# A change to a kernel

A Trainium2 kernel in raw Bass. Each change is traced through the code before it is run; then its result is given, and at the end why.

## The inputs

From the reference program:

~~~python
D_MODEL = 2048
BATCH = 1
SEQ = 256
DEPTH = 1
DEC_BATCH = 8
DEC_SEQ = 1
PAST_LEN = 1024
PAGE_SIZE = 128
A_HEADS = 8
A_DH = 128
A_W = A_HEADS * A_DH
MOBA_BLOCK = 256
MOBA_TOPK = 3
MOBA_Q_CHUNK = 32
T5_BUCKETS = 32
T5_MAX_DIST = 128
R_HEADS = 4
R_DK = 256
R_DV = 256
R_KW = R_HEADS * R_DK
R_VW = R_HEADS * R_DV
RET_CHUNK = 128
RET_ROPE_BASE = 10000.0
M_HEADS = 4
M_DH = 256
M_W = M_HEADS * M_DH
N_MEM = 256
D_FF = 5632
EPS = 1e-6
NEG_INF = -1e30
IN_SECTIONS = (A_W, A_W, A_W, R_KW, R_KW, R_VW, R_VW, M_W)
SPLIT_POINTS = tuple(int(s) for s in np.cumsum(IN_SECTIONS)[:-1])
IN_COLS = int(sum(IN_SECTIONS))
kernel_name = "hybrid_moba_retention_memory_decoder_step"
_drawn_inputs = setup_inputs
def setup_inputs(seed: int = 0) -> dict:
    key = jax.random.key(seed)
    ks = iter(jax.random.split(key, 48))
    n_pages = PAST_LEN // PAGE_SIZE
    used = DEC_BATCH * n_pages
    n_pool = used + used // 4
    def nrm(shape, scale):
        return jax.random.normal(next(ks), shape, jnp.float32) * scale
    def gain(shape):
        return 1.0 + nrm(shape, 0.05)
    page_table = jax.random.permutation(next(ks), n_pool)[:used].reshape(DEC_BATCH, n_pages).astype(jnp.int32)
    return {
        "x_prompt": nrm((BATCH, SEQ, D_MODEL), 1.0),
        "x_sample": nrm((DEC_BATCH, DEC_SEQ, D_MODEL), 1.0),
        "mem_prompt": nrm((BATCH, N_MEM, D_MODEL), 1.0),
        "cache_k": nrm((DEPTH, n_pool, PAGE_SIZE, A_HEADS, A_DH), 1.0),
        "cache_v": nrm((DEPTH, n_pool, PAGE_SIZE, A_HEADS, A_DH), 1.0),
        "cache_mem_k": nrm((DEPTH, DEC_BATCH, N_MEM, M_HEADS, M_DH), 1.0),
        "cache_mem_v": nrm((DEPTH, DEC_BATCH, N_MEM, M_HEADS, M_DH), 1.0),
        "state_ret": nrm((DEPTH, DEC_BATCH, R_HEADS, R_DK, R_DV), 0.1),
        "page_table": page_table,
        "t5_table": nrm((T5_BUCKETS, A_HEADS), 0.5),
        "ffn1_norm": gain((DEPTH, D_MODEL)),
        "ffn1_w1": nrm((DEPTH, D_MODEL, D_FF), D_MODEL ** -0.5),
        "ffn1_w3": nrm((DEPTH, D_MODEL, D_FF), D_MODEL ** -0.5),
        "ffn1_w2": nrm((DEPTH, D_FF, D_MODEL), D_FF ** -0.5),
        "mix_norm": gain((DEPTH, D_MODEL)),
        "mem_norm": gain((DEPTH, D_MODEL)),
        "w_in": nrm((DEPTH, D_MODEL, IN_COLS), D_MODEL ** -0.5),
        "w_mem_kv": nrm((DEPTH, D_MODEL, 2 * M_W), D_MODEL ** -0.5),
        "w_gate": nrm((DEPTH, D_MODEL, 3 * D_MODEL), D_MODEL ** -0.5),
        "b_gate": nrm((DEPTH, 3 * D_MODEL), 0.1),
        "w_br_moba": nrm((DEPTH, A_W, D_MODEL), A_W ** -0.5),
        "w_br_ret": nrm((DEPTH, R_VW, D_MODEL), R_VW ** -0.5),
        "w_br_mem": nrm((DEPTH, M_W, D_MODEL), M_W ** -0.5),
        "w_out": nrm((DEPTH, D_MODEL, D_MODEL), D_MODEL ** -0.5),
        "ffn2_norm": gain((DEPTH, D_MODEL)),
        "ffn2_w1": nrm((DEPTH, D_MODEL, D_FF), D_MODEL ** -0.5),
        "ffn2_w3": nrm((DEPTH, D_MODEL, D_FF), D_MODEL ** -0.5),
        "ffn2_w2": nrm((DEPTH, D_FF, D_MODEL), D_FF ** -0.5),
        "final_norm": gain((D_MODEL,)),
    }
def setup_inputs(seed=0):
    import zlib
    import numpy as np
    out = dict(_drawn_inputs(seed))
    spreads = {}
    factors = {'b_gate': 4.43, 'ffn2_norm': 3.003}
    for name, (base, spread) in spreads.items():
        noise = np.random.default_rng([zlib.crc32(name.encode()), seed]).standard_normal(out[name].shape)
        drawn = base * np.exp(spread * noise) if base else spread * noise
        out[name] = jnp.asarray(drawn.astype(out[name].dtype))
    for name, factor in factors.items():
        out[name] = (out[name] * factor).astype(out[name].dtype)
    return out
~~~

## The kernel

This version passes the check below. Parts that the changes do not touch are left out, as marked.

~~~python
import numpy as np
import concourse.bass as bass
import concourse.mybir as mybir
F32 = mybir.dt.float32
F32R = mybir.dt.float32r
I32 = mybir.dt.int32
ALU = mybir.AluOpType
ACT = mybir.ActivationFunctionType
AX = mybir.AxisListType
P = 128
D_MODEL, SEQ, DEC, PAST, PAGE = 2048, 256, 8, 1024, 128
A_HEADS, A_DH, MOBA_BLOCK, MOBA_TOPK, T5_BUCKETS, T5_MAX_DIST = 8, 128, 256, 3, 32, 128
R_HEADS, R_DK, R_DV, ROPE_BASE = 4, 256, 256, 10000.0
M_HEADS, M_DH, N_MEM = 4, 256, 256
BR_W = 1024
D_FF, EPS, NEG_INF = 5632, 1e-6, -1e30
N = SEQ + DEC
KT = D_MODEL // P
BT = BR_W // P
UK, UC = 8, 256
NPAGES = PAST // PAGE
N_BLOCKS = PAST // MOBA_BLOCK
HID = 16
FFN_BLOCKS = [(0, 16), (16, 16), (32, 12)]
B_MEM = 0
# ... lines 26 to 32 stand in the diff
B_END = B_FFN2 + FFN_BODIES
C_QA, C_QR, C_QM = 0, 3 * BR_W, 7 * BR_W
# ... lines 35 to 64 left out
def build(nc, d, o, sem, PS, block):
    base = -(-nc.sbuf_base // 64) * 64
    def at(name, shape, offset, dt=F32):
        return nc.alloc_sbuf_tensor_at(name, [P, *shape], dt, offset=base + offset)
    ROWT = N * 4
    A_X = 0
    A_H = A_X + KT * ROWT
    A_HID = A_H + 2 * KT * ROWT
    A_RAW = A_HID + 2 * HID * ROWT
    A_SPLIT = A_RAW + 4 * UK * UC * 4
    A_EV = A_SPLIT + 4 * UK * UC * 4
    A_SMALL = A_EV + 8 * ROWT
    A_MID = A_SMALL + 1856
    xT = at("xT", [KT, N], A_X)
    hH = at("hH", [KT, N], A_H, F32R)
    hL = at("hL", [KT, N], A_H + KT * ROWT, F32R)
# ... lines 81 to 85 left out
    EV = at("EV", [8, N], A_EV)
    off = A_SMALL
    def small(name, shape, dt=F32):
# ... lines 89 to 96 left out
    ptab = small("ptab", [DEC * NPAGES], I32)
# ... lines 98 to 102 left out
    MX = small("MX", [2, 2, 2])
    G_FFN1, G_MIX, G_MEM, G_FFN2, G_FINAL, G_BIAS = 0, 16, 32, 48, 64, 80
# ... lines 105 to 113 left out
    T8 = BT * ROWT
    HB = A_HID + 2 * BT * ROWT
    orH = at("orH", [BT, N], A_HID, F32R)
    orL = at("orL", [BT, N], A_HID + T8, F32R)
# ... lines 118 to 131 left out
    orS2 = at("orS2", [BT, DEC], HB + 2 * ROWT + 64 + 4096 + 8192 + 256)
    state = [at("state0", [R_HEADS, 2, R_DV], A_MID + 3 * T8),
# ... lines 134 to 158 stand in the diff
    qmS = at("qmS", [BR_W], A_MID + T8 + 16384)
    kvM = at("kvM", [4, BR_W], A_MID + T8)
# ... lines 161 to 167 stand in the diff
    t5row = at("t5row", [2 * SEQ], A_EV + 5184)
    def dec_tiles(kind, where, pages, heads):
# ... lines 170 to 182 left out
    DA = dec_tiles("A", DEC_A, NPAGES, A_HEADS)
# ... lines 184 to 190 stand in the diff
    silu_ready, prod_ready, hid_hi = sem("silu_ready"), sem("prod_ready"), sem("hid_hi")
    sig_ready, merge_step = sem("sig_ready"), sem("merge_step")
    rot_step = sem("rot_step")
# ... lines 194 to 201 stand in the diff
    stored = sem("stored")
    kept = sem("kept")
    turned, turn_out = sem("turned"), sem("turn_out")
    att_ps, att_sb, o_ps, o_sq, ms_ps, ms_ev, r_done, kd_ready, s_ps, s_out = map(sem, (
# ... lines 206 to 210 left out
    s_scaled, s_new, s_read, s_back, os_out = sem("s_scaled"), sem("s_new"), sem("s_read"), [
        sem(f"s_back{p}") for p in range(2)], sem("os_out")
    a_s, a_p, a_max, a_exp, a_norm, a_pt, a_ptc, a_o, a_hi, a_lo = map(sem, (
        "a_s", "a_p", "a_max", "a_exp", "a_norm", "a_pt", "a_ptc", "a_o", "a_hi", "a_lo"))
    bias_in = [sem(f"bias_in{p}") for p in range(2)]
# ... lines 216 to 228 stand in the diff
        turns.append((name, srcs, rows, width, dest))
# ... lines 230 to 244 left out
    def turn_samples(name, src, dest):
        for g in range(2):
            turn(name, [(src[:, 4 * g + k, SEQ:N], k) for k in range(4)], DEC, P,
                 dest[g * 512:(g + 1) * 512])
# ... lines 249 to 252 left out
    class RowDest:
        def __init__(self, t, *ix):
            self.t, self.ix = t, ix
# ... lines 256 to 267 stand in the diff
    for tt in range(2):
# ... lines 269 to 276 left out
    def turns_until(name):
        return turns_of(name)[-1][0] + 1
    def pe_turns(pe, name):
        for q, (_, srcs, rows_out, width, _) in turns_of(name):
            if q >= 2:
                pe.wait_ge(turn_out, q - 1)
            for src, block in srcs:
                n = src.shape[0]
                last = nc.tensor.transpose(PS[0:rows_out, q % 2, block * width:(block + 1) * width],
                                           src, ident[0:n, 0:n])
            last.then_inc(turned, 1)
    def act_turns(act, name):
        for q, (_, srcs, rows_out, width, dest) in turns_of(name):
            act.wait_ge(turned, q + 1)
            nc.scalar.activation(dest, PS[0:rows_out, q % 2, 0:len(srcs) * width].rearrange(
                "p (a c) -> p a c", a=len(srcs)), ACT.Copy).then_inc(turn_out, 1)
    def wait_count(eng, s, n):
        if not (isinstance(n, int) and n <= 0):
            eng.wait_ge(s, n)
    def first_apart(eng, n, body):
# ... lines 297 to 305 stand in the diff
        for c in range(2):
            for u in range(4):
                sp_unit(sp, B, c, u, W[(u % 2) * UK * P:(u % 2 + 1) * UK * P,
                                       bass.ds(col + 512 * c + UC * (u // 2), UC)])
    def sp_ffn(sp, B0, w1, w3, w2):
        B = B0
        for t0, n in FFN_BLOCKS:
# ... lines 313 to 319 left out
            nk = n // 2
            with sp.Fori(0, 2) as i:
                for c in range(2):
                    for u in range(4):
                        k0 = t0 + (u % 2) * nk
# ... lines 325 to 342 stand in the diff
            act.wait_ge(unit_used, 8 * B + 4 * c + u - 1)
        nc.scalar.activation(splitH[:, u % 2, 0:nk, :], raw[:, u, 0:nk, :], ACT.Copy).then_inc(hi_ready, 1)
    def dve_split(dve, B, c, u, nk=UK):
# ... lines 346 to 348 left out
    def split_body(split, eng, B, evac, nks=(8, 8, 8, 8), last=False):
        for c in range(2):
            split(eng, B, c, 2, nks[2])
            split(eng, B, c, 3, nks[3])
            if not (last and c == 1):
                nB, n_c = (B, 1) if c == 0 else (B + 1, 0)
                split(eng, nB, n_c, 0)
                split(eng, nB, n_c, 1)
            evac(B, c)
    def pe_unit(pe, B, c, u, rhs, tiles, n, start, stop):
        H, L = rhs
# ... lines 360 to 372 left out
    def pe_drained(pe, B):
        pe.wait_ge(set_free[0], B)
        pe.wait_ge(set_free[1], B)
    def pe_wide(pe, B, rhs, n=N, nk=UK):
        for c in range(2):
            pe_step_free(pe, B, c)
            for u in range(4):
                pe_unit(pe, B, c, u, rhs, range((u % 2) * nk, (u % 2 + 1) * nk), n, u % 2 == 0, u % 2 == 1)
    def pe_ffn(pe, B0):
        B = B0
        for _, n in FFN_BLOCKS:
# ... lines 384 to 387 left out
            pe_drained(pe, B)
# ... lines 389 to 405 stand in the diff
        def evac(B, c):
# ... lines 407 to 435 left out
        B, ups = B0, which * FFN_UPS
        on_act = split is act_split
        for blk, (_, n) in enumerate(FFN_BLOCKS):
# ... lines 439 to 454 left out
        src, n, _ = norm_args(name)
# ... lines 456 to 464 left out
        _, n, _ = norm_args(name)
# ... lines 466 to 476 left out
    def dve_norm(dve, link, name, out=None):
        src, n, g = norm_args(name)
# ... lines 479 to 632 left out
    class Kind:
        def __init__(self, name, heads, dt, et, causal, qT, kT, vtok, oH, oL, scale, q0):
            self.name, self.heads, self.dt, self.et, self.causal = name, heads, dt, et, causal
            self.qT, self.kT, self.vtok, self.oH, self.oL, self.scale = qT, kT, vtok, oH, oL, scale
# ... lines 637 to 644 stand in the diff
            if q >= 2:
                pe.wait_ge(a_p, q - 1)
# ... lines 647 to 755 left out
    class Decode:
        def __init__(self, name, pages, heads, kv, qB, t, qscr, base, scale, oT, oL):
            self.name, self.pages, self.heads, self.kv, self.qB, self.t = name, pages, heads, kv, qB, t
# ... lines 759 to 773 stand in the diff
                    n = p * K.pages + g
# ... lines 775 to 801 stand in the diff
                    ).then_inc(kv_used[s], 1)
    def dve_softmax(dve, link, K):
        t = K.t
        w = DEC * K.heads
        S, L = t["S"], t["L"]
# ... lines 807 to 811 left out
                nc.vector.tensor_copy(t["gate"][:, :, n, :], g2[:, :, n, 0, :])
            link(nc.vector.tensor_copy(t["excl"][:, :, 0, :], g2[:, :, 0, 1, :]))
            for n in range(N_BLOCKS):
                last = nc.vector.tensor_tensor(t["gate"][:, :, n, :], t["gate"][:, :, n, :], g2[:, :, n, 1, :], ALU.add)
# ... lines 816 to 823 left out
                    link(nc.vector.tensor_tensor(dst, t["gate"][:, :, m, :], t["gate"][:, :, n, :],
                                                 ALU.is_ge if m < n else ALU.is_gt))
# ... lines 826 to 865 left out
    def act_softmax(act, K):
        act.wait_ge(d_logit, K.q + 1)
        last = nc.scalar.activation(K.t["L"][:, :, :, :], K.t["L"][:, :, :, :], ACT.Exp)
        if K.name == "A":
            last = nc.scalar.activation(K.t["eo"][:, :, :], K.t["om"][:, :, :], ACT.Exp)
        last.then_inc(d_exp, 1)
    def pool_softmax(pool, K):
        pool.wait_ge(d_max, K.q + 1)
        nc.gpsimd.partition_all_reduce(K.t["mx"][:, :, :].rearrange("p b h -> p (b h)"),
                                       K.t["mp"][:, :, :].rearrange("p b h -> p (b h)"), P,
                                       bass.bass_isa.ReduceOp.max).then_inc(d_maxall, 1)
# ... lines 877 to 884 stand in the diff
                             K.t["S"][:, :, :, :].rearrange("p b g h -> p (b g h)"), start=True, stop=True
# ... lines 886 to 889 left out
    def pe_values(pe, K):
        pe.wait_ge(d_prob, K.q + 1)
        def body(i):
# ... lines 893 to 906 left out
    def dve_values(dve, K):
        s = (2 * K.pages - 1) % 4
        with dve.Fori(0, DEC // 2) as i:
            for p in range(2):
                n = K.base + DEC * K.pages + (p + 1) * K.pages - 1
# ... lines 912 to 920 stand in the diff
            link(nc.vector.tensor_tensor(t["o2"][:, :, :], vaS[:, :, :], t["eo"][:, :, :].rearrange("p b h -> p h b"),
# ... lines 922 to 928 stand in the diff
            d4 = dst[:, 4 * c:4 * c + 4, :]
            n = d4.shape[-1]
            nc.scalar.activation(d4, PS[:, 4 * c:4 * c + 4, 0:n], ACT.Copy).then_inc(set_free[c], 1)
        return evac
# ... lines 933 to 938 left out
    def rotate_evac(dve, link, dst, scale):
        def evac(B, c):
# ... lines 941 to 943 left out
            for h in range(2):
# ... lines 945 to 953 left out
                if h == 0:
# ... lines 955 to 1007 stand in the diff
            first_apart(eng, 4, body)
# ... lines 1009 to 1017 left out
    def _(sp):
# ... lines 1019 to 1023 left out
        sp.dma_start(xtok[:, :, :], d["x_prompt"].rearrange("(t p) c -> p t c", p=P)).then_inc(x_in, 16)
        sp.dma_start(stok[0:DEC, :], d["x_sample"]).then_inc(x_in, 16)
        sp_wide(sp, 0, d["w_mem_kv"], 0)
        sp_wide(sp, 1, d["w_mem_kv"], BR_W)
# ... lines 1028 to 1036 stand in the diff
        sp_ffn(sp, B_FFN2, d["ffn2_w1"], d["ffn2_w3"], d["ffn2_w2"])
        y0 = turns_of("y")[0][0]
        sp.wait_ge(turn_out, y0 + 8)
        sp.dma_start(o["y_prompt"].rearrange("(t p) c -> p t c", p=P), ytok[:, :, :]).then_inc(y_sent, 16)
# ... lines 1041 to 1044 left out
    def _(pool):
# ... lines 1046 to 1050 left out
        pool.dma_start(o["mem_v_prompt"].rearrange("(t p) c -> p t c", p=P), mvTok0[:, :, :]).then_inc(stored, 16)
        pool.dma_start(scratch["mv"].rearrange("(t p) c -> p t c", p=P), mvTok0[:, :, :]).then_inc(kept, 16)
# ... lines 1053 to 1059 stand in the diff
        pool.dma_start(decay[:, :, :], d["decay"]).then_inc(decay_in, 16)
        pool.wait_ge(turn_out, turns_until("r"))
        pool.dma_start(scratch["vr"], vrS[0:DEC, :]).then_inc(kept, 16)
# ... lines 1063 to 1069 left out
        pool.wait_ge(r_done, R_HEADS)
        pool_states(pool)
# ... lines 1072 to 1084 stand in the diff
        pool.dma_start(o["k_sample"], rows[0:DEC, 0, :]).then_inc(stored, 16)
        pool.dma_start(o["v_sample"], rows[0:DEC, 1, :]).then_inc(stored, 16)
# ... lines 1087 to 1113 stand in the diff
        pe.wait_ge(gain_in, 96)
# ... lines 1115 to 1131 left out
        pe_drained(pe, B_IN)
        pe_norm(pe, "mix")
# ... lines 1134 to 1140 stand in the diff
        pe.wait_ge(s_out, R_HEADS)
        pe_states(pe)
        pe.wait_ge(samp_sq, 1)
        for et in range(2):
            last = nc.tensor.matmul(PS[:, 5, 0:R_HEADS * DEC], ones[:, :],
# ... lines 1146 to 1154 stand in the diff
            nc.tensor.matmul(PS[:, 2, A_HEADS * g:A_HEADS * (g + 1)], bkd[0:T5_BUCKETS, g * P:(g + 1) * P],
                             t5w[0:T5_BUCKETS, :], start=True, stop=True)
        nc.tensor.matmul(PS[:, 2, 64:64 + A_HEADS], ones[0:1, :], t5w[0:1, :],
# ... lines 1158 to 1183 stand in the diff
        pe_norm(pe, "ffn2")
# ... lines 1185 to 1191 left out
    def _(act):
# ... lines 1193 to 1214 left out
        act.wait_ge(kept, 48)
        act_retention(act)
        act_states(act)
# ... lines 1218 to 1238 stand in the diff
        act.wait_ge(set_free[1], B_FFN2)
# ... lines 1240 to 1246 left out
    def _(dve):
        link = Link(dve, dve_link)
# ... lines 1249 to 1284 left out
        link(nc.vector.tensor_tensor(orS2[:, :, :], orS2[:, :, :], grT[:, :, SEQ:N], ALU.mult))
# ... lines 1286 to 1323 stand in the diff
        dve.wait_ge(set_free[1], B_FFN2)
# ... lines 1325 to 1361 left out
        PS = ctx.enter_context(nc.psum_tensor("PS", [P, 8, 512], F32))
# ... lines 1363 to 1366 left out
~~~

## The check

Each version is built for the chip and then run in the instruction-level simulator with its race detector on. The run must end, and the outputs must be finite and agree with the reference within bounds. A version can fail by a data race, a semaphore race, a deadlock, NaN or inf, wrong values, a read of memory that it has not written, or a refusal by the build. The simulator fills memory that was never written with NaN and refuses most reads of bytes that still belong to an earlier tile.

## Change 1, to the kernel above

~~~diff
--- before.py
+++ after.py
@@ -26,7 +26,7 @@
 B_FFN1 = B_MEM + 2
 FFN_BODIES = sum(n // 4 + 2 for _, n in FFN_BLOCKS)
 B_IN = B_FFN1 + FFN_BODIES
-B_IN_R, B_IN_A, B_IN_M = B_IN, B_IN + 4, B_IN + 7
+B_IN_R, B_IN_M, B_IN_A = B_IN, B_IN + 4, B_IN + 5
 B_GATE = B_IN + 8
 B_OUT = B_GATE + 12
 B_FFN2 = B_OUT + 2
@@ -134,25 +134,25 @@
              at("state1", [R_HEADS, 2, R_DV], A_MID + 4 * T8 + 8192)]
     sqb = at("sqb", [2, 2, SEQ], A_EV)
     attb = at("attb", [2, 2, SEQ], A_EV + 4096)
-    oaH = at("oaH", [BT, N], HB, F32R)
-    oaL = at("oaL", [BT, N], HB + T8, F32R)
+    oaH = at("oaH", [BT, N], A_MID + 34816, F32R)
+    oaL = at("oaL", [BT, N], A_MID + 34816 + T8, F32R)
     qaT = at("qaT", [BT, N], A_MID)
     kaT = at("kaT", [BT, N], A_MID + T8)
     vaT = at("vaT", [BT, N], A_MID + 2 * T8)
     vaTok = at("vaTok", [2, BR_W], A_MID + 3 * T8)
-    rows = at("rows", [3, BR_W], A_MID + 3 * T8 + 8192)
+    rows = at("rows", [3, BR_W], A_X)
     kaTok = at("kaTok", [2, BR_W], A_EV)
-    bias = at("bias", [2, 2, SEQ], A_MID + 3 * T8 + 8192 + 12288)
-    AD = A_MID + 16384
+    bias = at("bias", [2, 2, SEQ], A_X + 12288)
+    vaS = at("vaS", [BT, DEC], A_MID + 4 * T8)
+    own = at("own", [BT, DEC], A_MID + 4 * T8 + 256)
+    biasD = at("biasD", [NPAGES, A_HEADS], A_MID + 4 * T8 + 512)
     kvA = at("kvA", [4, BR_W], A_MID)
-    qBA = at("qBA", [2, BR_W], AD)
-    SMALL_D = A_MID + 3 * T8 + 8192 + 12288
-    vaS = at("vaS", [BT, DEC], SMALL_D + 4096)
-    own = at("own", [BT, DEC], SMALL_D + 4352)
-    biasD = at("biasD", [NPAGES, A_HEADS], SMALL_D + 4608)
-    DEC_A = A_MID + 3 * T8
-    omH = at("omH", [BT, N], A_MID + 2 * KT * ROWT, F32R)
-    omL = at("omL", [BT, N], A_MID + 2 * KT * ROWT + T8, F32R)
+    qBA = at("qBA", [2, BR_W], A_MID + 16384)
+    DEC_A = A_MID + 24576
+    Sb = at("Sb", [2, NPAGES, A_HEADS], A_EV + 4 * ROWT)
+    accT = at("accT", [KT, N], A_X)
+    omH = at("omH", [BT, N], HB, F32R)
+    omL = at("omL", [BT, N], HB + T8, F32R)
     qmT = at("qmT", [BT, N], A_MID)
     mkT = at("mkT", [BT, N_MEM], A_MID + T8)
     mvTok = at("mvTok", [2, BR_W], A_MID + T8 + 8192)
@@ -161,7 +161,7 @@
     qBM = at("qBM", [2, BR_W], A_MID)
     mgH = at("mgH", [KT, N], A_MID, F32R)
     mgL = at("mgL", [KT, N], A_MID + KT * ROWT, F32R)
-    assert A_MID + 3 * KT * ROWT <= nc.sbuf_usable_end - base
+    assert A_MID + 34816 + 2 * T8 <= nc.sbuf_usable_end - base
     t5w = at("t5w", [A_HEADS], A_EV)
     bkp = at("bkp", [SEQ], A_EV + 64)
     bkd = at("bkd", [PAST], A_EV + 1088)
@@ -184,7 +184,7 @@
     DM = dec_tiles("M", A_EV, 2, M_HEADS)
     scratch = {n: nc.dram_tensor(f"scratch_{n}", list(s), F32, kind="Internal").ap() for n, s in {
         "t5": (A_HEADS, P, 2 * SEQ), "qa": (DEC, BR_W), "vr": (DEC, BR_W), "qm": (DEC, BR_W),
-        "mkT": (P, BT * N_MEM), "mv": (N_MEM, BR_W)}.items()}
+        "mkT": (P, BT * N_MEM), "mv": (N_MEM, BR_W), "x": (P, KT * N)}.items()}
     raw_full = [sem(f"raw_full{u}") for u in range(4)]
     hi_ready, split_ready, unit_used = sem("hi_ready"), sem("split_ready"), sem("unit_used")
     set_free = [sem(f"set_free{c}") for c in range(2)]
@@ -194,8 +194,6 @@
     sq_ready, sq_used, ms_ready, sqrt_ready, norm_rows, norm_hi, norm_done = map(sem, (
         "sq_ready", "sq_used", "ms_ready", "sqrt_ready", "norm_rows", "norm_hi", "norm_done"))
     dve_link = sem("dve_link")
-    ms_in = sem("ms_in")
-    act_link = sem("act_link")
     x_in, mem_in, gain_in, ident_in, rot_in, decay_in, t5_in, pt_in = map(sem, (
         "x_in", "mem_in", "gain_in", "ident_in", "rot_in", "decay_in", "t5_in", "pt_in"))
     ones_set, mk_in = sem("ones_set"), sem("mk_in")
@@ -216,13 +214,16 @@
     t5_ps, t5_ready = sem("t5_ps"), sem("t5_ready")
     kv_full = [sem(f"kv_full{s}") for s in range(4)]
     kv_used = [sem(f"kv_used{s}") for s in range(4)]
+    page_full = [sem(f"page_full{s}") for s in range(4)]
+    q_in = [sem(f"q_in{s}") for s in range(2)]
     qb_in = [sem(f"qb_in{s}") for s in range(2)]
     kq_ready = sem("kq_ready")
     gate_ps, sum_ps, d_sb, d_exp, d_max, d_maxall, d_logit = map(sem, (
         "gate_ps", "sum_ps", "d_sb", "d_exp", "d_max", "d_maxall", "d_logit"))
     own_ready, r_all_done, samp_sq, samp_ms, samp_var, samp_sqrt, m_done, a_done = map(sem, (
         "own_ready", "r_all_done", "samp_sq", "samp_ms", "samp_var", "samp_sqrt", "m_done", "a_done"))
-    d_prob, d_o, d_os = sem("d_prob"), sem("d_o"), sem("d_os")
+    d_prob, d_os = sem("d_prob"), sem("d_os")
+    s_in_place, os_copied, x_kept, x_back = sem("s_in_place"), sem("os_copied"), sem("x_kept"), sem("x_back")
     y_sent = sem("y_sent")
     turns = []
     def turn(name, srcs, rows, width, dest):
@@ -256,12 +257,12 @@
         def __getitem__(self, cols):
             return self.t[(slice(0, DEC), *self.ix, cols)].rearrange("p (a c) -> p a c", a=4)
     turn_samples("r", vrT, RowDest(vrS))
+    turn_samples("m", qmT, RowDest(qmS))
     turn_tokens("a", vaT, vaTok)
     turn_tokens("a", kaT, kaTok)
     turn_samples("a", kaT, RowDest(rows, 0))
     turn_samples("a", vaT, RowDest(rows, 1))
     turn_samples("a", qaT, RowDest(rows, 2))
-    turn_samples("m", qmT, RowDest(qmS))
     ytok = at("ytok", [2, D_MODEL], A_MID)
     ystok = at("ystok", [D_MODEL], A_MID + 16384)
     yT = at("yT", [KT, N], A_HID)
@@ -297,9 +298,13 @@
         body(0)
         with eng.Fori(1, n) as i:
             body(i)
-    def sp_unit(sp, B, c, u, src):
+    def sp_unit_free(sp, B, c, u):
         if not (isinstance(B, int) and B == 0 and c == 0):
             sp.wait_ge(split_ready, 8 * B + 4 * c + u - 3)
+    def sp_unit(sp, B, c, u, src):
+        sp_unit_free(sp, B, c, u)
+        sp_unit_load(sp, u, src)
+    def sp_unit_load(sp, u, src):
         nk = src.shape[0] // P
         sp.dma_start(raw[:, u, 0:nk, :], src.rearrange("(k p) c -> p k c", p=P)).then_inc(raw_full[u], 16)
     def sp_wide(sp, B, W, col):
@@ -325,18 +330,56 @@
                         sp_unit(sp, i + B, c, u, w2[k0 * P:(k0 + nk) * P,
                                                     bass.ds(i * 1024 + (512 * c + UC * (u // 2)), UC)])
             B += 2
+    BRANCHES = [("w_br_ret", 1, (orH, orL)), ("w_br_mem", 2, (omH, omL)), ("w_br_moba", 0, (oaH, oaL))]
+    def sp_gate_unit(sp, r, i, c, u):
+        sp_unit_free(sp, i + (B_GATE + 4 * r), c, u)
+        sp_gate_load(sp, r, i, c, u)
+    def sp_gate_load(sp, r, i, c, u):
+        name, section, _ = BRANCHES[r]
+        col = i * 2 * UC + UC * c
+        if u < 2:
+            src = d["w_gate"][u * UK * P:(u + 1) * UK * P, bass.ds(col + section * D_MODEL, UC)]
+        else:
+            src = d[name][(u - 2) * 4 * P:(u - 1) * 4 * P, bass.ds(col, UC)]
+        sp_unit_load(sp, u, src)
+    def sp_page_number(sp, i, c, g):
+        return sp.value_load(ptab[0:1, bass.ds(i * 2 * NPAGES + (c * NPAGES + g), 1)],
+                             min_val=0, max_val=d["cache_k"].shape[0] - 1)
+    def sp_page(sp, values, page, i4, c, g):
+        s = g % 4
+        n0 = DKA.base // 4 + values * DEC * NPAGES // 4
+        sp.wait_ge(kv_used[s], i4 + (n0 + 2 * c + g // 4))
+        sp.dma_start(kvA[:, s, :], d["cache_v" if values else "cache_k"][bass.ds(page, 1), :, :].rearrange(
+            "a p c -> (a p) c")).then_inc(page_full[s], 16)
     def sp_gates(sp):
-        with sp.Fori(0, 4) as i:
-            for s in range(6):
-                b, c, br = s // 2, s % 2, s % 3
-                col = i * 512 + UC * (s // 3)
+        for u in range(4):
+            sp_gate_unit(sp, 0, 0, 0, u)
+        sp.wait_ge(kept, 96)
+        sp.wait_ge(a_lo, A_HEADS + M_HEADS)
+        for r in range(2):
+            def body(i):
+                i4 = i * 4 if isinstance(i, int) else sp.snap(i * 4)
+                for c in range(2):
+                    if r == 0:
+                        sp.wait_ge(kv_used[3], i4 + (DKA.base // 4 + 2 * c - 2))
+                        sp.dma_start(qBA[:, c, :], scratch["qa"][bass.ds(i * 2 + c, 1), :].to_broadcast(
+                            [P, BR_W])).then_inc(q_in[c], 16)
+                    for u in range(4):
+                        nr, ni, nc_ = (r, i, 1) if c == 0 else (r + 1, 0, 0) if isinstance(i, int) else (r, i + 1, 0)
+                        sp_unit_free(sp, ni + (B_GATE + 4 * nr), nc_, u)
+                        pages = [sp_page_number(sp, i, c, 2 * u + j) for j in range(2)]
+                        sp_gate_load(sp, nr, ni, nc_, u)
+                        sp_page(sp, r, pages[0], i4, c, 2 * u)
+                        sp_page(sp, r, pages[1], i4, c, 2 * u + 1)
+            with sp.Fori(0, 3) as i:
+                body(i)
+            body(3)
+        for u in range(4):
+            sp_gate_unit(sp, 2, 0, 1, u)
+        with sp.Fori(1, 4) as i:
+            for c in range(2):
                 for u in range(4):
-                    if u < 2:
-                        src = d["w_gate"][u * UK * P:(u + 1) * UK * P, bass.ds(col + br * D_MODEL, UC)]
-                    else:
-                        src = d[("w_br_moba", "w_br_ret", "w_br_mem")[br]][
-                            (u - 2) * 4 * P:(u - 1) * 4 * P, bass.ds(col, UC)]
-                    sp_unit(sp, i * 3 + (B_GATE + b), c, u, src)
+                    sp_gate_unit(sp, 2, i, c, u)
     def act_split(act, B, c, u, nk=UK):
         act.wait_ge(raw_full[u], 32 * B + 16 * (c + 1))
         if not (isinstance(B, int) and B == 0 and c == 0 and u < 2):
@@ -389,17 +432,32 @@
             with pe.Fori(0, 2) as i:
                 pe_wide(pe, i + B, (hidH, hidL), nk=n // 2)
             B += 2
-    def pe_gates(pe):
+    def pe_gates(pe, r):
         with pe.Fori(0, 4) as i:
-            for s in range(6):
-                B, c = i * 3 + (B_GATE + s // 2), s % 2
+            for c in range(2):
+                B = i + (B_GATE + 4 * r)
                 pe_step_free(pe, B, c)
-                o_br = ((oaH, oaL), (orH, orL), (omH, omL))[s % 3]
                 for u in range(4):
                     if u < 2:
                         pe_unit(pe, B, c, u, (hH, hL), range(u * UK, (u + 1) * UK), N, u == 0, u == 1)
                     else:
-                        pe_unit(pe, B, c, u, o_br, range((u - 2) * 4, (u - 1) * 4), N, u == 2, u == 3)
+                        if r == 1 and u == 2:
+                            pe.wait_ge(os_copied, i * 2 + (c + 1))
+                        pe_unit(pe, B, c, u, BRANCHES[r][2], range((u - 2) * 4, (u - 1) * 4), N, u == 2, u == 3)
+                    if r == 1 and u:
+                        if u == 1:
+                            pe.wait_ge(set_free[1 - c], B + c)
+                        for g in ((), (0, 1), (2, 3), (4, 5, 6, 7))[u]:
+                            pe_page(pe, i, c, g)
+    def pe_page(pe, i, c, g):
+        s = g % 4
+        pe.wait_ge(page_full[s], i * 64 + 16 * (DEC * NPAGES // 4 + 2 * c + g // 4 + 1))
+        for h in range(A_HEADS):
+            last = nc.tensor.matmul(
+                PS[:, 4 * (1 - c) + 3, h:h + 1], kvA[:, s, h * P:(h + 1) * P],
+                DA["L"][:, bass.ds(i * 2 + c, 1), g, h:h + 1].rearrange("p a h -> p (a h)"),
+                start=g == 0 and h == 0, stop=g == NPAGES - 1, skip_group_check=True)
+        last.then_inc(kv_used[s], 1)
     def step_made(eng, B, c):
         eng.wait_ge(unit_used, 8 * B + 4 * c + 4)
     def ffn_evac_act(act, up0, B0, i):
@@ -637,8 +695,8 @@
             self.q0 = q0
         def keys(self, it):
             return P * (it + 1) if self.causal else SEQ
-    KA = Kind("A", A_HEADS, 1, 1, True, qaT, kaT, vaTok, oaH, oaL, A_DH ** -0.5, 0)
-    KM = Kind("M", M_HEADS, 2, 2, False, qmT, mkT, mvTok, omH, omL, M_DH ** -0.5, A_HEADS)
+    KA = Kind("A", A_HEADS, 1, 1, True, qaT, kaT, vaTok, oaH, oaL, A_DH ** -0.5, M_HEADS)
+    KM = Kind("M", M_HEADS, 2, 2, False, qmT, mkT, mvTok, omH, omL, M_DH ** -0.5, 0)
     def pe_attend(pe, K):
         def scores(h):
             q = K.q0 + h
@@ -759,15 +817,15 @@
             self.qscr, self.base, self.scale, self.oH, self.oL = qscr, base, scale, oT, oL
             self.dh = BR_W // heads
             self.et = self.dh // P
-            self.q = 0 if name == "A" else 1
-    DKA = Decode("A", NPAGES, A_HEADS, kvA, qBA, DA, "qa", 0, A_DH ** -0.5, oaH, oaL)
-    DKM = Decode("M", 2, M_HEADS, kvM, qBM, DM, "qm", 2 * DEC * NPAGES, M_DH ** -0.5, omH, omL)
+            self.q = 1 if name == "A" else 0
+    DKM = Decode("M", 2, M_HEADS, kvM, qBM, DM, "qm", 0, M_DH ** -0.5, omH, omL)
+    DKA = Decode("A", NPAGES, A_HEADS, kvA, qBA, DA, "qa", 2 * DEC * 2, A_DH ** -0.5, oaH, oaL)
     def pool_decode(pool, K, values):
         def body(i):
             for p in range(2):
                 b = i * 2 + p
                 if not values:
-                    wait_count(pool, kq_ready, i * 2 * K.pages + K.q * DEC * NPAGES)
+                    wait_count(pool, kq_ready, i * 2 * K.pages)
                     pool.dma_start(K.qB[:, p, :], scratch[K.qscr][bass.ds(b, 1), :].to_broadcast([P, BR_W])
                                    ).then_inc(qb_in[p], 16)
                 for g in range(K.pages):
@@ -775,27 +833,21 @@
                     at_n = K.base + values * DEC * K.pages + n
                     s = n % 4
                     wait_count(pool, kv_used[s], i * (2 * K.pages // 4) + at_n // 4)
-                    if K.name == "A":
-                        page = pool.value_load(ptab[0:1, bass.ds(i * 2 * K.pages + n, 1)],
-                                               min_val=0, max_val=d["cache_k"].shape[0] - 1)
-                        src = d["cache_v" if values else "cache_k"][bass.ds(page, 1), :, :].rearrange(
-                            "a p c -> (a p) c")
-                    else:
-                        src = d["cache_mem_v" if values else "cache_mem_k"][
-                            bass.ds(b, 1), g * P:(g + 1) * P, :].rearrange("a p c -> (a p) c")
+                    src = d["cache_mem_v" if values else "cache_mem_k"][
+                        bass.ds(b, 1), g * P:(g + 1) * P, :].rearrange("a p c -> (a p) c")
                     pool.dma_start(K.kv[:, s, :], src).then_inc(kv_full[s], 16)
         first_apart(pool, DEC // 2, body)
     def dve_scores(dve, K):
         with dve.Fori(0, DEC // 2) as i:
             for p in range(2):
-                dve.wait_ge(qb_in[p], i * 16 + 64 * K.q + 16)
+                dve.wait_ge(qb_in[p], i * 16 + 16)
                 for g in range(K.pages):
                     n = p * K.pages + g
                     s = n % 4
                     dve.wait_ge(kv_full[s], i * (16 * (2 * K.pages // 4)) + 16 * ((K.base + n) // 4 + 1))
                     last = nc.vector.tensor_tensor(K.kv[:, s, :], K.kv[:, s, :], K.qB[:, p, :], ALU.mult)
                     last.then_inc(kq_ready, 1)
-                    dve.wait_ge(kq_ready, i * 2 * K.pages + (K.q * DEC * NPAGES + n + 1))
+                    dve.wait_ge(kq_ready, i * 2 * K.pages + (n + 1))
                     nc.vector.tensor_reduce(
                         K.t["S"][:, bass.ds(i * 2 + p, 1), g, :].rearrange("p a h -> p (a h)"),
                         K.kv[:, s, :].rearrange("p (h c) -> p h c", h=K.heads), AX.X, ALU.add
@@ -877,8 +929,7 @@
     def pe_softmax(pe, K):
         w = DEC * K.heads
         if K.name == "A":
-            for s in range(4):
-                pe.wait_ge(kv_used[s], (K.base + DEC * K.pages) // 4)
+            pe.wait_ge(s_in_place, DEC)
             nc.tensor.matmul(PS[:, 1, 0:w], ones[:, :], own[:, :, :].rearrange("p h b -> p (h b)"),
                              start=True, stop=True)
             nc.tensor.matmul(PS[:, 0, 0:DEC * K.pages * K.heads], ones[:, :],
@@ -912,9 +963,8 @@
                 dve.wait_ge(kv_used[n % 4], i * (2 * K.pages // 4) + (n // 4 + 1))
                 nc.vector.tensor_copy(K.t["oS"][:, :, bass.ds(i * 2 + p, 1)],
                                       PS[:, 4 + p, 0:BT].rearrange("p (a c) -> p a c", c=1)).then_inc(d_os, 1)
-    def dve_decode_out(dve, link, K):
+    def dve_decode_out(dve, link, K, done):
         t = K.t
-        dve.wait_ge(d_os, 8 * K.q + 8)
         o_s = t["oS"][:, :, :]
         if K.name == "A":
             link(nc.vector.tensor_tensor(t["eo"][:, :, :], t["eo"][:, :, :], t["x1"][:, :, :], ALU.mult))
@@ -922,7 +972,8 @@
                                          ALU.mult))
             link(nc.vector.tensor_tensor(o_s, o_s, t["o2"][:, :, :], ALU.add))
         link(nc.vector.tensor_copy(K.oH[:, :, SEQ:N], o_s))
-        link(nc.vector.tensor_tensor(K.oL[:, :, SEQ:N], o_s, K.oH[:, :, SEQ:N].bitcast(F32), ALU.subtract))
+        nc.vector.tensor_tensor(K.oL[:, :, SEQ:N], o_s, K.oH[:, :, SEQ:N].bitcast(F32),
+                                ALU.subtract).then_inc(done, 1)
     def copy_evac(eng, dst, sc=True):
         def evac(B, c):
             step_made(eng, B, c)
@@ -955,53 +1006,73 @@
                     link(last)
             last.then_inc(set_free[c], 1)
         return evac
-    def gate_evac_act(act, i, s):
+    def gate_evac_act(act, i, r):
         def evac(B, c):
             step_made(act, B, c)
             for m in range(2):
-                g = bass.ds(i * 4 + (G_BIAS + KT * (s % 3) + 2 * (s // 3) + m), 1)
+                g = bass.ds(i * 4 + (G_BIAS + KT * BRANCHES[r][1] + 2 * c + m), 1)
                 last = nc.scalar.activation(EV[:, 2 * c + m, :], PS[:, 4 * c + m, 0:N], ACT.Sigmoid,
                                             bias=gT[:, g])
             last.then_inc(sig_ready, 1)
         return evac
-    def gate_evac_dve(dve, i, s):
-        MS = 4
+    def gate_evac_dve(dve, i, r):
         def evac(B, c):
-            br, p = s % 3, s // 3
-            dve.wait_ge(sig_ready, i * 6 + (s + 1))
-            if br == 0:
-                wait_count(dve, merge_step, i * 2 * MS + MS * p)
-                nc.vector.tensor_tensor(EV[:, 4:6, :], EV[:, 2 * c:2 * c + 2, :],
-                                        PS[:, 4 * c + 2:4 * c + 4, 0:N], ALU.mult).then_inc(set_free[c], 1)
+            acc = accT[:, bass.ds(i * 4 + 2 * c, 2), :]
+            gate, proj = EV[:, 2 * c:2 * c + 2, :], PS[:, 4 * c + 2:4 * c + 4, 0:N]
+            dve.wait_ge(sig_ready, i * 2 + (8 * r + c + 1))
+            if r == 0:
+                nc.vector.tensor_tensor(acc, gate, proj, ALU.mult).then_inc(set_free[c], 1)
                 return
-            n = lambda k: i * 2 * MS + (MS * p + k)
-            if br == 2:
-                dve.wait_ge(merge_step, n(1))
-            nc.vector.tensor_tensor(EV[:, 6:8, :], EV[:, 2 * c:2 * c + 2, :],
-                                    PS[:, 4 * c + 2:4 * c + 4, 0:N], ALU.mult).then_inc(set_free[c], 1)
+            done = i * 2 + c if r == 1 else i * 6 + (8 + 3 * c)
+            wait_count(dve, merge_step, done)
+            nc.vector.tensor_tensor(EV[:, 6:8, :], gate, proj, ALU.mult).then_inc(set_free[c], 1)
             dve.wait_ge(set_free[c], B + 1)
-            if br == 1:
-                dve.wait_ge(set_free[1 - c], B + c)
-            nc.vector.tensor_tensor(EV[:, 4:6, :], EV[:, 4:6, :], EV[:, 6:8, :], ALU.add).then_inc(merge_step, 1)
-            if br == 2:
-                hi = mgH[:, bass.ds(i * 4 + 2 * p, 2), :]
-                dve.wait_ge(merge_step, n(2))
-                nc.vector.tensor_copy(hi, EV[:, 4:6, :]).then_inc(merge_step, 1)
-                dve.wait_ge(merge_step, n(3))
-                nc.vector.tensor_tensor(mgL[:, bass.ds(i * 4 + 2 * p, 2), :], EV[:, 4:6, :],
+            nc.vector.tensor_tensor(acc, acc, EV[:, 6:8, :], ALU.add).then_inc(merge_step, 1)
+            if r == 2:
+                hi = mgH[:, bass.ds(i * 4 + 2 * c, 2), :]
+                dve.wait_ge(merge_step, done + 1)
+                nc.vector.tensor_copy(hi, acc).then_inc(merge_step, 1)
+                dve.wait_ge(merge_step, done + 2)
+                nc.vector.tensor_tensor(mgL[:, bass.ds(i * 4 + 2 * c, 2), :], acc,
                                         hi.bitcast(F32), ALU.subtract).then_inc(merge_step, 1)
         return evac
-    def split_gates(split, eng):
+    def dve_page(dve, i, c, g):
+        s = g % 4
+        n0 = DKA.base // 4
+        if g == 0:
+            dve.wait_ge(q_in[c], i * 16 + 16)
+            wait_count(dve, s_in_place, i * 2 + (c - 1))
+        dve.wait_ge(page_full[s], i * 64 + 16 * (2 * c + g // 4 + 1))
+        for h in range(A_HEADS):
+            k = kvA[:, s, h * P:(h + 1) * P]
+            last = nc.vector.tensor_tensor_reduce(k, k, qBA[:, c, h * P:(h + 1) * P], 1.0, 0.0,
+                                                  ALU.mult, ALU.add, Sb[:, c, g, h:h + 1])
+        last.then_inc(kv_used[s], 1)
+        if g == NPAGES - 1:
+            dve.wait_ge(kv_used[s], i * 4 + (n0 + 2 * c + 2))
+            nc.vector.tensor_copy(DA["S"][:, bass.ds(i * 2 + c, 1), :, :], Sb[:, c:c + 1, :, :]
+                                  ).then_inc(s_in_place, 1)
+    def dve_sample_out(dve, i, c):
+        n0 = DKA.base // 4 + DEC * NPAGES // 4
+        dve.wait_ge(kv_used[3], i * 4 + (n0 + 2 * c + 2))
+        nc.vector.tensor_copy(DA["oS"][:, :, bass.ds(i * 2 + c, 1)],
+                              PS[:, 4 * (1 - c) + 3, 0:BT].rearrange("p (a c) -> p a c", c=1)
+                              ).then_inc(os_copied, 1)
+    def split_gates(split, eng, r):
+        on_act = split is act_split
         def body(i):
-            for s in range(6):
-                B, c = i * 3 + (B_GATE + s // 2), s % 2
-                split(eng, B, c, 2, 4)
-                split(eng, B, c, 3, 4)
+            B = i + (B_GATE + 4 * r)
+            for c in range(2):
                 nB, n_c = (B, 1) if c == 0 else (B + 1, 0)
-                split(eng, nB, n_c, 0)
-                split(eng, nB, n_c, 1)
-                (gate_evac_act if split is act_split else gate_evac_dve)(eng, i, s)(B, c)
-        if split is act_split:
+                for j, (b, cc, u, nk) in enumerate(((B, c, 2, 4), (B, c, 3, 4), (nB, n_c, 0, UK), (nB, n_c, 1, UK))):
+                    split(eng, b, cc, u, nk)
+                    if not on_act and r == 0:
+                        dve_page(eng, i, c, 2 * j)
+                        dve_page(eng, i, c, 2 * j + 1)
+                (gate_evac_act if on_act else gate_evac_dve)(eng, i, r)(B, c)
+                if not on_act and r == 1:
+                    dve_sample_out(eng, i, c)
+        if on_act or r == 2:
             with eng.Fori(0, 4) as i:
                 body(i)
         else:
@@ -1028,9 +1099,10 @@
         sp_ffn(sp, B_FFN1, d["ffn1_w1"], d["ffn1_w3"], d["ffn1_w2"])
         with sp.Fori(0, 4) as i:
             sp_wide(sp, i + B_IN_R, d["w_in"], i * BR_W + C_QR)
+        sp_wide(sp, B_IN_M, d["w_in"], C_QM)
         with sp.Fori(0, 3) as i:
             sp_wide(sp, i + B_IN_A, d["w_in"], i * BR_W + C_QA)
-        sp_wide(sp, B_IN_M, d["w_in"], C_QM)
+        sp.wait_ge(pt_in, 16)
         sp_gates(sp)
         with sp.Fori(0, 2) as i:
             sp_wide(sp, i + B_OUT, d["w_out"], i * BR_W)
@@ -1053,7 +1125,9 @@
         pool.dma_start(scratch["mkT"], mkT0[:, :, :].rearrange("p a c -> p (a c)")).then_inc(kept, 16)
         pool.wait_ge(kept, 32)
         pool.wait_ge(stored, 32)
-        pool.wait_ge(unit_used, 8 * B_IN)
+        pool.wait_ge(set_free[0], B_IN)
+        pool.wait_ge(set_free[1], B_IN)
+        pool.dma_start(scratch["x"], xT[:, :, :].rearrange("p a c -> p (a c)")).then_inc(x_kept, 16)
         pool.dma_start(cosT[:, :], d["cos"]).then_inc(rot_in, 16)
         pool.dma_start(sinT[:, :], d["sin"]).then_inc(rot_in, 16)
         pool.dma_start(kdecay[:, :, :], d["kdecay"]).then_inc(decay_in, 16)
@@ -1072,13 +1146,23 @@
         pool.wait_ge(s_back[0], 64)
         pool.wait_ge(s_back[1], 64)
         pool.wait_ge(r_all_done, 1)
+        pool.dma_start(mkT[:, :, :].rearrange("p a c -> p (a c)"), scratch["mkT"]).then_inc(mk_in, 16)
+        pool.dma_start(mvTok[:, :, :], scratch["mv"].rearrange("(t p) c -> p t c", p=P)).then_inc(mk_in, 16)
+        pool.wait_ge(turn_out, turns_until("m"))
+        pool.dma_start(scratch["qm"], qmS[0:DEC, :]).then_inc(kept, 16)
+        pool.wait_ge(kept, 64)
+        pool.wait_ge(a_lo, M_HEADS)
+        pool_decode(pool, DKM, 0)
+        pool_softmax(pool, DKM)
+        pool_decode(pool, DKM, 1)
+        pool.wait_ge(m_done, 1)
         pool.dma_start(t5w[0:T5_BUCKETS, :], d["t5_table"]).then_inc(t5_in, 16)
         pool.dma_start(bkp[0:T5_BUCKETS, :], d["bucket_prompt"]).then_inc(t5_in, 16)
         pool.dma_start(bkd[0:T5_BUCKETS, :], d["bucket_decode"]).then_inc(t5_in, 16)
         pool.wait_ge(t5_ready, 1)
         pool.dma_start(scratch["t5"], t5row[0:A_HEADS, :].unsqueeze(1).to_broadcast([A_HEADS, P, 2 * SEQ])
                        ).then_inc(kept, 16)
-        pool.wait_ge(kept, 64)
+        pool.wait_ge(kept, 80)
         pool.wait_ge(turn_out, turns_until("a"))
         pool.dma_start(o["v_prompt"].rearrange("(t p) c -> p t c", p=P), vaTok[:, :, :]).then_inc(stored, 16)
         pool.dma_start(o["k_prompt"].rearrange("(t p) c -> p t c", p=P), kaTok[:, :, :]).then_inc(stored, 16)
@@ -1087,27 +1171,17 @@
         pool.dma_start(scratch["qa"], rows[0:DEC, 2, :]).then_inc(kept, 16)
         for h in range(A_HEADS):
             if h >= 2:
-                pool.wait_ge(a_p, h - 1)
+                pool.wait_ge(a_p, M_HEADS + h - 1)
             for it in range(2):
                 diag = bass.AP(tensor=scratch["t5"].tensor, offset=h * P * 2 * SEQ + SEQ - 1 - it * P,
                                ap=[[2 * SEQ - 1, P], [1, SEQ]])
                 pool.dma_start(bias[:, h % 2, it, :], diag).then_inc(bias_in[h % 2], 16)
-        pool.wait_ge(kept, 80)
+        pool.wait_ge(kept, 96)
         pool.wait_ge(stored, 96)
-        pool.wait_ge(a_lo, A_HEADS)
-        pool_decode(pool, DKA, 0)
         pool_softmax(pool, DKA)
-        pool_decode(pool, DKA, 1)
-        pool.wait_ge(a_done, 1)
-        pool.dma_start(mkT[:, :, :].rearrange("p a c -> p (a c)"), scratch["mkT"]).then_inc(mk_in, 16)
-        pool.dma_start(mvTok[:, :, :], scratch["mv"].rearrange("(t p) c -> p t c", p=P)).then_inc(mk_in, 16)
-        pool.wait_ge(turn_out, turns_until("m"))
-        pool.dma_start(scratch["qm"], qmS[0:DEC, :]).then_inc(kept, 16)
-        pool.wait_ge(kept, 96)
-        pool.wait_ge(a_lo, A_HEADS + M_HEADS)
-        pool_decode(pool, DKM, 0)
-        pool_softmax(pool, DKM)
-        pool_decode(pool, DKM, 1)
+        pool.wait_ge(merge_step, 8 + 3 * 8)
+        pool.dma_start(xT[:, :, :].rearrange("p a c -> p (a c)"), scratch["x"]).then_inc(x_back, 16)
+        pool.wait_ge(x_back, 16)
     @block.tensor
     def _(pe):
         pe.wait_ge(ident_in, 16)
@@ -1134,7 +1208,7 @@
         pe.wait_ge(norm_done, 3)
         with pe.Fori(0, 4) as i:
             pe_wide(pe, i + B_IN_R, (hH, hL))
-        pe_drained(pe, B_IN_A)
+        pe_drained(pe, B_IN_M)
         pe_turns(pe, "r")
         pe.wait_ge(turn_out, turns_until("r"))
         pe_retention(pe)
@@ -1146,9 +1220,19 @@
                                     orS2[:, et:BT:2, :], start=et == 0, stop=et == 1)
         last.then_inc(samp_ms, 1)
         pe.wait_ge(r_all_done, 1)
+        pe_wide(pe, B_IN_M, (hH, hL))
+        pe_drained(pe, B_IN_A)
+        pe_turns(pe, "m")
+        pe.wait_ge(turn_out, turns_until("m"))
+        pe.wait_ge(mk_in, 32)
+        pe_attend(pe, KM)
+        pe.wait_ge(a_lo, M_HEADS)
+        pe_softmax(pe, DKM)
+        pe_values(pe, DKM)
+        pe.wait_ge(m_done, 1)
         with pe.Fori(0, 3) as i:
             pe_wide(pe, i + B_IN_A, (hH, hL))
-        pe_drained(pe, B_IN_M)
+        pe_drained(pe, B_GATE)
         pe.wait_ge(t5_in, 48)
         nc.tensor.matmul(PS[0:A_HEADS, 3, 0:SEQ], t5w[0:T5_BUCKETS, :], bkp[0:T5_BUCKETS, :], start=True, stop=True)
         for g in range(NPAGES):
@@ -1158,26 +1242,18 @@
                          start=True, stop=True).then_inc(t5_ps, 1)
         pe_turns(pe, "a")
         pe.wait_ge(turn_out, turns_until("a"))
-        pe.wait_ge(t5_ready, 2)
+        pe.wait_ge(own_ready, 1)
         pe_attend(pe, KA)
-        pe.wait_ge(own_ready, 1)
-        pe.wait_ge(a_lo, A_HEADS)
+        pe.wait_ge(a_lo, M_HEADS + A_HEADS)
+        pe_gates(pe, 0)
+        pe_drained(pe, B_GATE + 4)
         pe_softmax(pe, DKA)
-        pe_values(pe, DKA)
+        pe.wait_ge(d_prob, 2)
+        pe_gates(pe, 1)
         pe.wait_ge(a_done, 1)
-        pe_wide(pe, B_IN_M, (hH, hL))
-        pe_drained(pe, B_GATE)
-        pe_turns(pe, "m")
-        pe.wait_ge(turn_out, turns_until("m"))
-        pe.wait_ge(mk_in, 32)
-        pe_attend(pe, KM)
-        pe.wait_ge(a_lo, A_HEADS + M_HEADS)
-        pe_softmax(pe, DKM)
-        pe_values(pe, DKM)
-        pe.wait_ge(m_done, 1)
-        pe_gates(pe)
+        pe_gates(pe, 2)
         pe_drained(pe, B_OUT)
-        pe.wait_ge(merge_step, 4 * KT // 2)
+        pe.wait_ge(merge_step, 8 + 3 * 8)
         with pe.Fori(0, 2) as i:
             pe_wide(pe, i + B_OUT, (mgH, mgL))
         pe_drained(pe, B_FFN2)
@@ -1218,21 +1294,24 @@
         act.wait_ge(samp_var, 1)
         nc.scalar.activation(rt[:, 0:R_HEADS * DEC], rs[:, 0:R_HEADS * DEC], ACT.Sqrt).then_inc(samp_sqrt, 1)
         act.wait_ge(r_all_done, 1)
-        split_body(act_split, act, B_IN_A, copy_evac(act, qaT))
-        split_body(act_split, act, B_IN_A + 1, copy_evac(act, kaT))
-        split_body(act_split, act, B_IN_A + 2, copy_evac(act, vaT))
-        act.wait_ge(s_back[0], 64)
-        act.wait_ge(s_back[1], 64)
-        act.wait_ge(kept, 64)
-        act_turns(act, "a")
-        act_attend(act, KA)
-        act_softmax(act, DKA)
-        act.wait_ge(a_done, 1)
         split_body(act_split, act, B_IN_M, copy_evac(act, qmT))
         act_turns(act, "m")
         act_attend(act, KM)
         act_softmax(act, DKM)
-        split_gates(act_split, act)
+        act.wait_ge(m_done, 1)
+        act.wait_ge(s_back[0], 64)
+        act.wait_ge(s_back[1], 64)
+        split_body(act_split, act, B_IN_A, copy_evac(act, qaT))
+        split_body(act_split, act, B_IN_A + 1, copy_evac(act, kaT))
+        split_body(act_split, act, B_IN_A + 2, copy_evac(act, vaT))
+        act.wait_ge(kept, 80)
+        act.wait_ge(x_kept, 16)
+        act_turns(act, "a")
+        act_attend(act, KA)
+        split_gates(act_split, act, 0)
+        act_softmax(act, DKA)
+        split_gates(act_split, act, 1)
+        split_gates(act_split, act, 2)
         with act.Fori(0, 2) as i:
             split_body(act_split, act, i + B_OUT, none)
         act.wait_ge(set_free[0], B_FFN2)
@@ -1286,38 +1365,38 @@
         link(nc.vector.tensor_copy(orH[:, :, SEQ:N], orS2[:, :, :]))
         nc.vector.tensor_tensor(orL[:, :, SEQ:N], orS2[:, :, :], orH[:, :, SEQ:N].bitcast(F32),
                                 ALU.subtract).then_inc(r_all_done, 1)
+        split_body(dve_split, dve, B_IN_M, none)
+        dve_attend(dve, link, KM)
+        dve_scores(dve, DKM)
+        for s in range(4):
+            dve.wait_ge(kv_used[s], DEC * 2 // 4)
+        dve_softmax(dve, link, DKM)
+        dve_values(dve, DKM)
+        dve.wait_ge(d_os, DEC)
+        dve_decode_out(dve, link, DKM, m_done)
         for k in range(3):
             split_body(dve_split, dve, B_IN_A + k, none)
         dve.wait_ge(t5_ps, 1)
         nc.vector.memset(t5row[0:A_HEADS, SEQ:2 * SEQ], NEG_INF)
         nc.vector.tensor_copy(biasD[:, :, :].rearrange("p g h -> p (g h)"), PS[:, 2, 0:64])
         nc.vector.tensor_copy(bias0[:, :], PS[:, 2, 64:64 + A_HEADS])
-        link(nc.vector.tensor_copy(t5row[0:A_HEADS, 0:SEQ], PS[0:A_HEADS, 3, 0:SEQ]))
-        nc.vector.tensor_copy(vaS[:, :, :], vaT[:, :, SEQ:N]).then_inc(t5_ready, 1)
+        nc.vector.tensor_copy(t5row[0:A_HEADS, 0:SEQ], PS[0:A_HEADS, 3, 0:SEQ]).then_inc(t5_ready, 1)
+        nc.vector.tensor_copy(vaS[:, :, :], vaT[:, :, SEQ:N])
         nc.vector.tensor_tensor(own[:, :, :], qaT[:, :, SEQ:N], kaT[:, :, SEQ:N], ALU.mult).then_inc(own_ready, 1)
-        dve.wait_ge(own_ready, 1)
-        nc.vector.tensor_copy(MX[:, 0, 0, :], own[:, 0, 0:2]).then_inc(t5_ready, 1)
-        dve.wait_ge(kept, 80)
+        dve.wait_ge(kept, 96)
         dve.wait_ge(stored, 96)
         dve_attend(dve, link, KA)
-        dve.wait_ge(kept, 80)
-        dve_scores(dve, DKA)
-        for s in range(4):
-            dve.wait_ge(kv_used[s], DEC * NPAGES // 4)
+        dve.wait_ge(x_kept, 16)
+        split_gates(dve_split, dve, 0)
+        dve.wait_ge(s_in_place, DEC)
         dve_softmax(dve, link, DKA)
-        dve_values(dve, DKA)
-        dve_decode_out(dve, link, DKA)
-        nc.vector.tensor_copy(MX[:, 0, 0, :], own[:, 0, 0:2]).then_inc(a_done, 1)
-        split_body(dve_split, dve, B_IN_M, none)
-        dve_attend(dve, link, KM)
-        dve_scores(dve, DKM)
-        for s in range(4):
-            dve.wait_ge(kv_used[s], (DKM.base + DEC * 2) // 4)
-        dve_softmax(dve, link, DKM)
-        dve_values(dve, DKM)
-        dve_decode_out(dve, link, DKM)
-        nc.vector.tensor_copy(MX[:, 0, 0, :], DM["oS"][:, 0, 0:2]).then_inc(m_done, 1)
-        split_gates(dve_split, dve)
+        nc.vector.memset(DA["oS"][:, :, :], 0.0).then_inc(os_copied, 1)
+        dve.wait_ge(os_copied, 1)
+        split_gates(dve_split, dve, 1)
+        dve.wait_ge(os_copied, DEC + 1)
+        dve_decode_out(dve, link, DKA, a_done)
+        split_gates(dve_split, dve, 2)
+        dve.wait_ge(x_back, 16)
         with dve.Fori(0, 2) as i:
             split_body(dve_split, dve, i + B_OUT, add_evac_dve(dve, i, 1.0))
         dve.wait_ge(set_free[0], B_FFN2)
~~~

### Trace

1. Hunks in order.
- Body order becomes R, M, A: `B_IN_M = B_IN + 4`, `B_IN_A = B_IN + 5`.
- SBUF: `oaH/oaL` to `A_MID+34816`, `omH/omL` to `HB`, `rows`, `bias`, `accT` over `A_X`; `vaS/own/biasD`, `DEC_A`, `Sb` placed anew; new assert.
- `scratch["x"]` added; semaphores `page_full`, `q_in`, `s_in_place`, `os_copied`, `x_kept`, `x_back` added; `ms_in`, `act_link`, `d_o` removed.
- Turn "m" precedes "a".
- `sp_gates` runs branch by branch and loads `qBA` and pages.
- `pe_gates(pe, r)`, `pe_page` into bank `4*(1-c)+3`.
- `q0`, `K.q`, `base` swapped; `pool_decode`, `dve_scores` serve M only.
- `pe_softmax` waits `s_in_place`; `dve_decode_out` takes `done`.
- Gate evacuation into `accT`; `dve_page`, `dve_sample_out`, `split_gates(r)`.
- Programs of SP, POOL, PE, ACT, DVE reordered; `xT` saved and restored.

2. Space. `ROWT` = 1056, `T8` = 8448. The old assert asks `A_MID + 50688`; the new asks `A_MID + 34816 + 16896 = A_MID + 51712`. `A_MID` = 16896+33792+33792+32768+32768+8448+1856 = 160320, so the end is 212032 bytes. The Trainium skill (SBUF — State Buffer) gives about 208 KiB usable: under 1,000 bytes spare. The exact `sbuf_usable_end - base` is not printed. `mgH/mgL` end at 33792, below `oaH`.

3. `kv_used` for the K pages. `DKA.base` = 32, `n0` = 8. M leaves 8 per slot (16 K and 16 V pages over 4 slots). `sp_page` i=0,c=0,g=0 waits 8: met. g=4 waits 9: the `dve_page` increment of g=0. `page_full` waits 16, 32, then 48 for c=1; the last is 192+64 = 256, the sixteenth load per slot. The `qBA` reload waits `kv_used[3] >= i4+8+2c-2`: i=1,c=0 gives 10, reached after sample 0's g=7. The copy waits 10 for sample 0, 24 for sample 7. For r=1, `n0` = 24; `pe_page` first waits 16*17 = 272. These counts agree.

4. Cycle between SP and DVE in r=0? SP waits `split_ready >= 8B+4+u-3` for u=0, which is split (B,0,0), done before the gates. It then loads pages 0,1; DVE runs split (B,0,2), pages 0,1, split (B,0,3), pages 2,3. SP's u=2 needs split (B,0,2), and page 4 needs page 0 used; both come earlier on DVE. In r=1, PE uses pages 0,1 after unit 2, SP's page 4 follows them, and PE's g=4..7 follow unit 3, whose weights were loaded one step earlier. No cycle forms.

5. `os_copied`. Increments: the `memset` of `DA["oS"]` gives 1, then one per `dve_sample_out`, total 9, matching `DEC + 1`. PE waits `i*2 + c + 1` before unit 2: step t needs t+1, so t copies, samples 0..t-1. Sample t-1 sat in bank `4*(1-c')+3` with c' = 1-c, which is `4c+3`, the projection bank of step t. The wait covers exactly that reuse; step 0 is met by the memset.

6. Page bank against the gate evacuation. Step (i,c) writes bank `4(1-c)+3`, read as `proj` by the previous step. `pe.wait_ge(set_free[1 - c], B + c)`: c=1 needs `set_free[0] >= B+1`, the evacuation of (B,0); c=0 needs `set_free[1] >= B`, that of (B-1,1). Both close it. The copy waits `kv_used[3] >= i*4+24+2c+2` = 26 for sample 0, raised by the last matmul of g=7; the Trainium skill (TensorE: Matmul & The Clock Gate) states that matmuls complete in program order. `start` only at g=0,h=0 clears the bank's bits, and columns 1..7 overwrite on first touch. After r=1, sample 7 (c=1) lies in bank 3; `pe.wait_ge(a_done, 1)` precedes r=2, and DVE raises it after `os_copied >= 9`.

7. `merge_step`. r=1 gives 8 increments, waits 0..7; r=2 waits 8, 11, ..., 18+11 = 29, ending at 32 = `8 + 3*8`. Is the r=0 write of `acc` ordered before the r=1 add? It increments `set_free[c]`, and DVE waits `set_free[c] >= B+1` before the add. The r=1 add precedes r=2 through `done >= 8`. `sig_ready` runs 1..24.

8. `A_X` reuse. The save waits `set_free >= B_IN`. ACT waits `x_kept` before `act_turns(act, "a")` writes `rows`. POOL writes `bias` after `turn_out` of "a", which follows that wait. `accT` is written after DVE waits `x_kept`, `kept >= 96`, `stored >= 96` and `dve_attend`. The restore waits `merge_step >= 32`; DVE waits `x_back` before `add_evac_dve`. `kept` counts 32, vr 48, qm 64, t5 80, qa 96, each separated by a wait at the full value.

9. `t5_ready` moved. It now fires from the `t5row[0:A_HEADS, 0:SEQ]` copy with no `link`. POOL then reads all `2*SEQ` columns, including those of the `memset` three instructions earlier on DVE. The increment fires at completion of a later instruction of the same in-order queue, and two instructions intervene. PE waits `own_ready`, raised after the reads of banks 2 and 3 and of `vaT`, before `pe_attend`. Whether the detector counts earlier DVE instructions as covered is not printed.

10. T5 tiles over `EV`. `t5w`, `bkp`, `bkd` overlay `DM` tiles at `A_EV`; POOL loads them after `m_done`. `kaTok` at `A_EV` spans 8192 bytes over `t5row` (5184..7232); ACT waits `kept >= 80` first. PE's turns follow the T5 matmuls. `Sb` covers 4224..4736, inside `EV[4]`, now unused by the gates; `EV[:, 6:8]` starts at 6336. Its writes follow `stored >= 96`.

11. `kvA`, `qBA`, `DA` over `qaT/kaT/vaT/vaTok`. SP waits `kept >= 96` and `a_lo >= 12`. The store of `vaTok` (25344..33536) overlaps `DA` from 24576 only; DVE writes `DA["S"]` after `stored >= 96`. `qBA` (16384..24576) overlaps `vaT`, whose DVE reader precedes `dve_attend`. `DA` has 9216 bytes before `vaS` at 33792; its sizes are left out. In r=2, `mgH/mgL` overwrite `kvA`, `qBA`, `DA`; the first write follows `merge_step >= 9` and PE's `a_done` wait through `sig_ready`.

12. `omH` at `HB` overlays `orS2`; M's writes follow `r_all_done`. The removed `d_os` wait reappears as `d_os >= DEC` for M and `os_copied >= 9` for A. `pe_softmax(DKA)` writes banks 0,1 after `pe_drained(B_GATE + 4)`; r=1 starts after `d_prob >= 2`.

13. New operands. `tensor_tensor_reduce` has SBUF operands all starting at partition 0, float32; the Trainium skill does not say more about this form. `Sb[:, c]` reuse waits `s_in_place >= i*2+c-1`: sample 2 needs 1, the copy of sample 0. The wait for `pt_in` on SP precedes `value_load`. The bodies of `dve_softmax` and `pe_values` are partly left out.

14. Weighing. No printed line gives a certain fault. Possible ones, in rank: a race report on the unlinked DVE writes of step 9, a build refusal over space or SP registers, then values. The riskiest new access is `pe_page` writing the other set's bank 3 or 7, closed by `pe.wait_ge(set_free[1 - c], B + c)` and `pe.wait_ge(os_copied, i * 2 + (c + 1))`. The version is expected to pass, with moderate confidence.

Verdict before the run: it passes the check (chance of passing: 57 in 100).

### Result

The version passed the check.

## Why change 1 passed

A near version deadlocked:

~~~text
DeadlockException: Deadlock detected!
simulate(): machine quiescent with 15 timeline(s) still parked — deadlock:
  Core 0: PE waits for ACT, ACT waits for PE.
  The program has branches, so an instruction said to be still to come may never run.
  Core 0: PE is stuck at I-6807 (EventSemaphore, just before kernel.py:284): set_free0 (Sem107
~~~

From that version to this one (the hunks that bear on the fault; 5 others are left out):

~~~diff
--- before.py
+++ after.py
@@ -1208,5 +1209,5 @@
         with pe.Fori(0, 4) as i:
             pe_wide(pe, i + B_IN_R, (hH, hL))
-        pe_drained(pe, B_IN_A)
+        pe_drained(pe, B_IN_M)
         pe_turns(pe, "r")
         pe.wait_ge(turn_out, turns_until("r"))
~~~

The easiest break lay in a line far from the new gate code: PE's `pe_drained` before `pe_turns(pe, "r")`. By the code, `pe_drained(pe, B)` waits for both `set_free` semaphores to reach B, one increment per evacuated body, so B may not exceed the bodies PE has issued by then. `FFN_BODIES` is 6+6+5 = 17, so `B_IN` = 19. After the four R bodies, 19 to 22, `set_free[0]` stands at 23. In the kernel before the change `B_IN_A` was `B_IN + 4` = 23, so `pe_drained(pe, B_IN_A)` was met. The reorder makes `B_IN_A` 24 and `B_IN_M` 23, and this version writes `pe_drained(pe, B_IN_M)`.

The near version kept `B_IN_A`. Count 24 comes only from ACT's `copy_evac` of body `B_IN_M`. ACT reaches it after `act.wait_ge(r_all_done, 1)` and `step_made`, and both need PE work issued after that wait: `pe_turns(pe, "r")`, retention and `pe_wide(pe, B_IN_M, (hH, hL))`. The message fits: "PE waits for ACT, ACT waits for PE", with PE stuck on `set_free0` "just before kernel.py:284", likely the first transpose of `pe_turns`. The later drains follow the same rule: `pe_drained(pe, B_IN_A)` after the M body is 24, and `pe_drained(pe, B_GATE)` after three A bodies is 27.

On a chip. No chip run of this version is shown, and a pass in the simulator leaves that open.

The trace in hindsight. Two steps hold a false detail, and neither changes its conclusion. Step 4 says that in r=1 PE uses pages 0,1 after unit 2, but `((), (0, 1), (2, 3), (4, 5, 6, 7))[u]` places them after `u == 1`, and pages 2,3 after `u == 2`. Step 12 says that `omH` overlays `orS2`, but `orS2` starts 14720 bytes past `HB`, inside `omL` (8448 to 16896 past `HB`). Steps 3 to 7 carried the forecast: the `kv_used`, `page_full`, `os_copied` and `merge_step` counts recount as given, as does the end at 212032 bytes. The trace did not check the renumbered `pe_drained(pe, B_IN_M)`, 23 against four R bodies from 19, which is the line separating this version from the deadlock; step 1 listed it only as a reordering. Steps 2, 9, 11 and 13 rested on unprinted lines or limits. The run settles, for the build and simulator only, that the space fits, `tensor_tensor_reduce` builds and the unlinked `memset` of `t5row` draws no race report.

To carry over. When a change swaps the order of named body constants such as `B_IN_M` and `B_IN_A`, evaluate every wait that uses one of them as a count, unchanged lines included, against the number of bodies issued before that wait.
